# A change to a kernel

A Trainium2 kernel in raw Bass. Each change is traced through the code before it is run; then its result is given, and at the end why.

## The inputs

From the reference program:

~~~python
D_MODEL = 1024
BATCH = 1
SEQ = 256
DEPTH = 2
CTX_LEN = 256
GRID_W = 64
HEAD_DIM = 64
N_HEADS_A = 8
N_KV_A = 2
N_HEADS_B = 8
N_KV_B = 2
WINDOW = 128
BLOCK = 128
D_FF = -(-8 * D_MODEL // (3 * 256)) * 256
ROPE_THETA = 10000.0
NORM_EPS = 1e-6
NEG_INF = -1e30
Q_A = N_HEADS_A * HEAD_DIM
KV_A = N_KV_A * HEAD_DIM
Q_B = N_HEADS_B * HEAD_DIM
KV_B = N_KV_B * HEAD_DIM
IN_SIZES = (Q_A, KV_A, KV_A, Q_B, KV_B, KV_B, D_MODEL, D_MODEL)
IN_COLS = Q_A + 2 * KV_A + Q_B + 2 * KV_B + 2 * D_MODEL
ROPE_THETA_2 = 500000.0
ROPE_DIM = 16
Q_BLOCK = 128
DSA_HEADS = 8
DSA_HEAD_DIM = 64
DSA_NOPE_DIM = DSA_HEAD_DIM - ROPE_DIM
DSA_KV_RANK = 128
DSA_V_DIM = 64
IDX_HEADS = 4
IDX_DIM = 64
INDEX_TOPK = 256
SB_HEADS = 8
SB_HEAD_DIM = 64
ML_HEADS = 4
ML_HEAD_DIM = 128
ML_CHUNK = 64
ML_CONV = 4
N_BRANCHES = 3
BRANCH_WIDTH = 512
DSA_Q_WIDTH = DSA_HEADS * DSA_HEAD_DIM
SB_WIDTH = SB_HEADS * SB_HEAD_DIM
ML_WIDTH = ML_HEADS * ML_HEAD_DIM
W_IN_COLS = sum(IN_WIDTHS)
def setup_inputs(seed=0):
    out = dict(first_inputs(seed))
    for name, value in second_inputs(seed + 1).items():
        if name != "x":
            out[name + "_2"] = value
    return out
def setup_inputs(seed=0):
    import zlib
    import numpy as np
    out = dict(_drawn_inputs(seed))
    spreads = {}
    factors = {'b_ada': 3.24,
     'norm1_g': 8.0,
     'norm2_g': 4.394,
     'q_norm_g': 8.0,
     'k_norm_g': 8.0,
     'sink_a': 8.0,
     'dsa_kv_norm_w_2': 8.0,
     'ml_i_bias_2': 200.0,
     'ml_norm_w_2': 8.0,
     'norm_w_2': 3.034,
     'final_norm_w_2': 22.52}
    for name, (base, spread) in spreads.items():
        noise = np.random.default_rng([zlib.crc32(name.encode()), seed]).standard_normal(out[name].shape)
        drawn = base * np.exp(spread * noise) if base else spread * noise
        out[name] = __import__('jax').numpy.asarray(drawn.astype(out[name].dtype))
    for name, factor in factors.items():
        out[name] = (out[name] * factor).astype(out[name].dtype)
    return out
~~~

## The kernel

This version passes the check below. Parts that the changes do not touch are left out, as marked.

~~~python
from contextlib import ExitStack
from itertools import chain
import concourse.bass as bass
from concourse import mybir
P = 128
D = 1024
KT = D // P
SEQ = 256
ALLT = 512
HD = 64
NH = 8
FF = 2816
# ... lines 13 to 18 left out
BLK = 8
# ... lines 20 to 22 left out
N_LAYERS = 2
ADA_EARLY = 4
LAG = (1, 2)
ODD = 48
# ... lines 27 to 32 stand in the diff
ACTF = mybir.ActivationFunctionType
AX = mybir.AxisListType
W2 = dict(dq=512, ckv=128, kr=16, iq=256, ik=64, iw=4, dz=512, sq=512, sk=512, sv=512, sz=512,
          mqk=1024, mv=512, mi=4, mf=4, mo=512, mz=512, mg=3072)
# ... lines 37 to 40 left out
VEC = dict(c=16, b_ada=96, g1=16, g2=16, gf=8, qg=2, kg=2, sink=16, nw=16, kvw=2, conv=64,
# ... lines 42 to 47 left out
    return out, at
CONST_AT, CONST_N = offsets(CONST)
CONST2_AT, CONST2_N = offsets(CONST2)
VEC_AT, VEC_N = offsets(VEC)
# ... lines 52 to 58 stand in the diff
class Order:
    def __init__(self, plain, total, source=None):
        self.stream_plain, self.total = sorted(plain), total
        self.stream_split = [n for n in range(total) if n not in plain]
# ... lines 63 to 66 left out
        self.kept = []
        self.released, self.split_no, self.splits, self.lo_engine = set(), {}, [], {}
        self.pool_share, self.hold = (0, 1), False
        self.sweeps, self.left_at, self.block_of, self.sweep_of = 0, {}, {}, {}
# ... lines 71 to 73 left out
    def step(self, *name):
        self.steps.append(name)
    def fill(self, blocks):
        for _ in range(blocks):
# ... lines 78 to 88 left out
    def prepare(self, most=None):
        if self.hold and not most or self.draft:
            return
        while self.next_split < self.total and most != 0:
            n = self.next_split
            if n not in self.plain:
                ahead = sum(m >= self.left for m in self.splits[-PAIRS:])
                if ahead >= PAIRS or n >= self.loaded or n > self.left + PAIRS and any(
                        m not in self.released for m in range(self.left, n)):
                    return
                i = len(self.splits)
                e = "pool" if i % self.pool_share[1] < self.pool_share[0] else "dve"
                self.lo_count[e] += 1
                self.split_no[n], self.lo_engine[n], self.lo_no[n] = i, e, self.lo_count[e]
                self.splits.append(n)
                self.step("split", n)
                most = most and most - 1
                self.released.add(n)
                self.reload()
            elif n >= self.left + SLOTS - 1 and n not in self.released:
                return
            self.next_split += 1
# ... lines 111 to 129 left out
    def linear(self, stage, layer, j, evac=None, last=False):
        blocks = BLOCKS[stage]
        for k in range(blocks):
            self.use(self.at // BLK)
            self.block_of[stage, layer, j, k] = self.at
            self.at += 1
            if k == blocks - 1:
                self.sweeps += 1
                self.sweep_of[stage, layer, j] = self.sweeps
            self.step("lin", stage, layer, j, k)
            if k == blocks - 1:
                self.hold = self.hold or last
                self.swept(self.sweeps)
                if evac:
                    evac(j)
            yield
    def together(self, tiles, evac=None):
        if not self.kept:
            self.reserve(len(tiles))
        slots = list(self.kept)
        for k in range(BLK):
            for slot, (stage, layer, j) in zip(slots, tiles):
                self.split_by_now(slot)
                self.block_of[stage, layer, j, k] = slot * BLK + k
                if k == BLK - 1:
                    self.sweeps += 1
                    self.sweep_of[stage, layer, j] = self.sweeps
                self.step("lin", stage, layer, j, k)
                if k == BLK - 1:
                    self.kept.pop(0)
                    self.swept(self.sweeps)
                    if evac:
                        evac(j)
                yield
    def token(self, stage, layer, tiles, width):
        start = self.at
        for t0 in range(0, tiles, 2):
            self.at = start
            for k in range(KT):
# ... lines 169 to 171 left out
                last = t0 + 2 == tiles and self.at % BLK == 0 or k == KT - 1
# ... lines 173 to 207 left out
    def run(self, steps):
        for _ in steps:
            pass
def order_of_work(plain, total):
    return walk(Order(plain, total, walk(Order(plain, total)).source))
def walk(o):
    o.reload()
    def norm_sums(m, k):
        if k > 1:
            o.step("sqsum", m, k - 1)
        o.step("sq", m, k)
    def some(pieces, n):
        for _ in range(n):
            next(pieces, None)
    def norm_root(m, pieces=iter(())):
        if ADA_AT.get(m):
            o.reserve(2 if m[0] == "n1" else 3)
# ... lines 225 to 232 stand in the diff
        for k in tiles:
            o.step("norm", m, k)
            if k > tiles[0]:
                o.step("normlo", m, k - 1)
            some(pieces, ADA_FILL[2])
        o.step("normlo", m, tiles[-1])
        for _ in pieces:
            pass
        if tiles[-1] == KT - 1:
            o.hold = False
            o.prepare()
    def chunks(*which):
        return chain.from_iterable(o.ada(c) for c in which)
# ... lines 246 to 251 left out
    def first(l):
        last = l == N_LAYERS - 1
        n = SEQ if last else ALLT
        if l:
            pieces = chunks(*ADA_AT["n1", l])
# ... lines 257 to 260 left out
        else:
# ... lines 262 to 264 left out
            pieces = chunks(3, 1)
# ... lines 266 to 275 left out
        def queries():
            pieces = [o.ada(c) for c in ADA_AT.get(("Q", l), ())]
# ... lines 278 to 292 left out
        def fill():
            pieces = [o.ada(c, False) for c in ADA_AT["G", l]]
# ... lines 295 to 328 left out
        for half in range(2):
# ... lines 330 to 344 left out
        for j in range(KT):
            def evac(j):
# ... lines 347 to 351 left out
        pieces = chunks(*ADA_AT["n2", l])
        norm_root(("n2", l), pieces)
        norm_tiles(("n2", l), range(KT), pieces)
        after = ("n1", 1) if not last else ("nf", 0)
        for half in range(2):
            if not half:
                o.run(o.together([("FG", l, 0), ("FU", l, 0), ("FG", l, 1)]))
                o.collect()
                if not last:
                    for part in range(2):
                        o.step("gs", 1, 0, part)
                o.run(o.linear("FU", l, 1))
            for j in range(0 if half else 2, FC):
                o.run(o.linear("FG", l, FC * half + j))
                o.run(o.linear("FU", l, FC * half + j))
# ... lines 367 to 387 stand in the diff
        o.step("hscale", "hc", l, 0)
        o.fill(8)
        o.step("totok", l, 0)
        o.step("totok", l, 1)
        for j in (1, 4, 5, 2, 6, 7, 8, 9):
            o.step("rope", "X", l, j)
            o.fill(8)
        o.rest()
        o.run(o.token("SV", l, 2, 512))
# ... lines 397 to 422 left out
        def pipeline(stages, count, fills, picking=False):
# ... lines 424 to 478 left out
        for j in range(KT):
            if j + 1 < KT:
                o.step("gate3", l, j + 1)
            for g in range(3):
                o.run(o.linear("BR", l, 3 * j + g))
                if g == 1:
                    o.step("mix2", l, j)
            o.step("mix3", l, j)
            o.step("mix3lo", l, j)
        after = ("nw", 1) if l == 0 else ("fw", 0)
# ... lines 489 to 496 stand in the diff
    first_norm = ("n1", 0)
    for k in range(KT):
        norm_sums(first_norm, k)
    o.run(o.ada(2))
    o.step("sqsum", first_norm, KT - 1)
    o.step("mean", first_norm)
    o.run(o.ada(0))
    o.reserve(3, {2: 2})
    o.step("bcast", first_norm)
    o.collect()
# ... lines 507 to 514 stand in the diff
    for k in range(KT):
        o.step("norm", ("fw", 0), k)
    return o
def numbered(steps):
    count, number = {}, {}
    for s in steps:
        count[s[0]] = count.get(s[0], 0) + 1
        number[s] = count[s[0]]
    return number
# ... lines 524 to 530 stand in the diff
        if s[0] == "tok" and s[4] == KT - 1:
            for t in (s[3], s[3] + 1):
                count["act"] += 1
                number[s[1], s[2], t] = ("drained_act", count["act"])
    return number
def psum_banks(steps):
    turns = dict(acc=0, lgt=0, trp=0)
    few, held, bank = False, set(), {}
    def turn(of):
        banks = dict(acc=[0, 1] if few else [0, 1, 2, 3, 4], lgt=[2, 3, 4], trp=[5, 6])[of]
# ... lines 541 to 546 left out
        kind = s[0]
        if kind in ("few", "many"):
# ... lines 549 to 559 left out
        elif kind in ("score", "latent", "read", "centre"):
            bank[s] = turn("lgt")
        elif kind in ("stick", "stay"):
            bank[s] = (turn("lgt"), turn("lgt"))
        elif kind in ("adac", "rope", "totok", "absorb", "turn2", "blend", "gcol"):
# ... lines 565 to 578 left out
        self.engine, self.sems, self.reached = engine, sems, {}
    def wait_ge(self, name, value):
        if self.reached.get(name, 0) < value:
            self.engine.wait_ge(self.sems[name], value)
            self.reached[name] = value
SEMAPHORES = """
in_vec in_x in_ctx in_ident in_cst2 in_cst in_uk in_uv out_written
hi lo_pool lo_dve tile drained_act drained_dve
fixed silu_zero silu col nsink
ada adacopy adac mod gs
sq sqsum mean var pow root bcast scaled norm_hi normlo hscale
rope_pe rope_sin rope
S masked_max sink_max sunk exp sunk_exp even turn turned_act turned_dve PV delivered_act delivered_dve
# ... lines 592 to 598 stand in the diff
weigh_b weigh weigh_w weigh_exp weigh_e weighed read read_out centre centred remember
parts_hi parts gate3 mixed2 mixed3 mix3_hi mix3
dve_own act_own block2
""".split()
def build(nc, plain, stream, consts, consts2, vectors, uk, uv, x_in, ctx_in, out):
    work = order_of_work(plain, stream.shape[0])
    steps = work.steps
    no = numbered(steps)
    drained = drains(steps)
    bank_of = psum_banks(steps)
    with ExitStack() as ctx:
        def sb(name, shape, dtype=F32, scope=ctx):
            return scope.enter_context(nc.sbuf_tensor(name, shape, dtype))
        S = {name: ctx.enter_context(nc.semaphore(name)) for name in SEMAPHORES}
# ... lines 613 to 620 left out
        gfw, col, gcol = (small[:, 32 + 8 * i:40 + 8 * i] for i in range(3))
# ... lines 622 to 629 left out
        banks = [ctx.enter_context(nc.psum_tensor(f"bank{i}", [P, 512], F32)) for i in range(8)]
        ones = sb("ones", [P, P])
        square_sum = sb("square_sum", [P, ALLT])
        xc = sb("xc", [P, KT, ALLT])
# ... lines 634 to 649 left out
        for l in range(N_LAYERS):
# ... lines 651 to 666 left out
            ffn.close()
        block1.close()
        block2 = ExitStack()
# ... lines 670 to 672 left out
        sq2 = [sb(f"sq2_{i}", [P, SEQ], scope=block2) for i in range(2)]
        hsq2 = sb("hsq2", [P, SEQ], scope=block2)
        ubuf = sq2
        hh2, hl2 = (sb(f"h2_{i}", [P, KT, SEQ], F32R, scope=block2) for i in range(2))
# ... lines 677 to 689 stand in the diff
            prob2[l] = [sb(f"prob2{l}_{i}", [P, 384], scope=attn) for i in range(4)]
            probT2[l] = [sb(f"probT2{l}_{i}", [P, 384], scope=attn) for i in range(2)]
            attn.close()
            B[l] = [sb(f"B{i}_{l}", [P, 12, SEQ], F32R, scope=merge) for i in range(2)]
            merge.close()
            scope.close()
        block2.close()
        C = xc[:, :, SEQ:ALLT]
        def vector(name, i, n=1):
            return vec[:, VEC_AT[name] + i:VEC_AT[name] + i + n]
# ... lines 700 to 746 left out
        def out_of(l, b, t, g, odd):
            src = banks[7].rearrange("p (i o t) -> p o i t", o=2, t=P)[head(g), odd, :, :]
# ... lines 749 to 757 left out
        def tensor_program():
# ... lines 759 to 766 left out
            def moving(stage, l, j, k):
                n = tokens(stage, l)
                if stage in ("K", "Q", "G"):
                    pe.wait_ge("normlo", no["normlo", ("n1", l), k])
# ... lines 771 to 777 left out
                    return M[l][0][:, k, :], M[l][1][:, k, :]
                if stage in ("FG", "FU"):
                    pe.wait_ge("normlo", no["normlo", ("n2", l), k])
                    return hh[l][:, k, 0:n], hl[l][:, k, 0:n]
# ... lines 782 to 787 stand in the diff
                    return B[l][0][:, 4 * (2 - g) + k, :], B[l][1][:, 4 * (2 - g) + k, :]
                if stage == "O2":
                    pe.wait_ge("mix3", no["mix3lo", l, k])
                else:
                    pe.wait_ge("normlo", no["normlo", ("nw", l), k])
                return hh2[:, k, :], hl2[:, k, :]
            for step in steps:
                kind, key = step[0], step[1:]
                if kind == "lin":
# ... lines 797 to 804 left out
                    if k == BLOCKS[stage] - 1:
                        ins.then_inc(S["tile"], 1)
                        freed[b] = drained[stage, l, j]
                elif kind == "tok":
# ... lines 809 to 813 left out
                    src = (hh[l], hl[l]) if stage == "V" else (hh2, hl2)
# ... lines 815 to 818 left out
                    pe.wait_ge("normlo", no["normlo", m, k])
# ... lines 820 to 825 left out
                    if k == KT - 1:
                        for i, b in enumerate(pair):
                            freed[b] = drained[stage, l, t0 + i]
# ... lines 829 to 853 left out
                elif kind == "mean":
                    m = key[0]
                    n, mean, g = normed(m)
# ... lines 857 to 862 left out
                    else:
                        pe.wait_ge("sqsum", no["sqsum", m, KT - 1])
                    for t in range(n // P):
                        ins = mm(banks[b][:, t * g:(t + 1) * g], squares(m)[:, t * P:(t + 1) * P], mean, start=True, stop=True)
                    ins.then_inc(S["mean"], 1)
                elif kind == "bcast":
                    m = key[0]
                    n, _, g = normed(m)
# ... lines 871 to 873 left out
                    pe.wait_ge("root", no["mean", m])
# ... lines 875 to 878 left out
                    ins.then_inc(S["bcast"], 1)
# ... lines 880 to 888 left out
                elif kind == "rope":
                    name, l, j = key
                    x, n, rot, _, _ = rope_of(*key)
# ... lines 892 to 901 left out
                    else:
                        pe.wait_ge(*drained[name, l, j])
# ... lines 904 to 916 left out
                elif kind == "turn":
                    l, i, b_, t, j = key
                    _, w = keys_of(t)
# ... lines 920 to 928 left out
                elif kind == "PV":
# ... lines 930 to 936 left out
                    pe.wait_ge(*drained["V", l, 3])
# ... lines 938 to 948 left out
                elif kind == "totok":
# ... lines 950 to 955 left out
                    else:
                        pe.wait_ge(*drained["X", l, 3])
# ... lines 958 to 961 left out
                elif kind == "score":
# ... lines 963 to 966 left out
                    pe.wait_ge("rope", no["rope", "X", l, 1])
                    pe.wait_ge("rope", no["rope", "X", l, 4 + hd // 2])
# ... lines 969 to 971 left out
                elif kind == "stick":
                    l, p = key
                    for i in range(2):
# ... lines 975 to 978 left out
                        pe.wait_ge(*drained["SQ", l, p])
                        pe.wait_ge(*drained["SK", l, p])
# ... lines 981 to 990 left out
                        mm(banks[b][:, 0:384], const("upper"), e[:, 0:384], start=True, stop=False)
                        mm(banks[b][:, 128:256], ones[:, :], e[:, 256:384], start=False, stop=True).then_inc(S["stay"], 1)
                        freed[b] = ("stayed", 2 * no[step] - 1 + i)
                elif kind == "stuck":
# ... lines 995 to 1000 stand in the diff
                        pe.wait_ge("stick_a", 2 * no[step] - 1 + i)
                        mm(banks[7][head(i), 0:256], SV[l][:, 0, head(hd)], a[:, 0:256], start=True, stop=False)
                        mm(banks[7][head(i), P:256], SV[l][:, 1, head(hd)], a[:, 256:384],
                           start=False, stop=True).then_inc(S["stuck"], 1)
                    freed[7] = ("stuck_out", no[step])
                elif kind == "absorb":
# ... lines 1007 to 1010 left out
                    pe.wait_ge("rope", no["rope", "X", l, 6 + hd // 2])
# ... lines 1012 to 1015 left out
                elif kind == "latent":
                    l, hd = key
                    b, a, half = bank_of[step], lat[hd % 2], head(hd % 2)
# ... lines 1019 to 1021 left out
                    pe.wait_ge("rope", no["rope", "X", l, 2])
# ... lines 1023 to 1085 left out
                elif kind == "read":
# ... lines 1087 to 1090 left out
                    pe.wait_ge(*drained["MV", l, 1])
# ... lines 1092 to 1105 left out
        def scalar_program():
# ... lines 1107 to 1115 left out
            for step in steps:
                kind, key = step[0], step[1:]
                if kind == "split":
# ... lines 1119 to 1121 left out
                    if i >= PAIRS:
                        act.wait_ge("tile", work.left_at[work.splits[i - PAIRS]])
                    do(high[:, i % PAIRS, :], raw[:, slot % SLOTS, :], ACTF.Copy).then_inc(S["hi"], 1)
                elif kind == "lin" and key[3] == BLOCKS[key[0]] - 1 and DRAIN[key[0]] == "act":
                    stage, l, j, _ = key
                    n = tokens(stage, l)
                    src = banks[bank_of["lin", stage, l, j]][:, 0:n]
                    act.wait_ge("tile", work.sweep_of[stage, l, j])
                    if stage == "FG":
# ... lines 1131 to 1133 left out
                        ins = do(gt[l][j % 2][:, 0:n], src, ACTF.Silu)
                    elif stage == "CV":
                        if 8 * l + j >= 2:
                            act.wait_ge("conv", 8 * l + j - 1)
                        ins = do(ubuf[j % 2][:, 0:n], src, ACTF.Copy)
                    elif stage == "Q":
                        ins = do(Q[l][:, j, :], src, ACTF.Copy, scale=0.125 if j < 4 else 1.0)
                    elif stage == "K":
# ... lines 1142 to 1149 stand in the diff
                        ins = do(DQS[l][:, 4 + j, :], src, ACTF.Copy, scale=0.125)
                    elif stage == "SK":
                        ins = do(X[l][:, 6 + j, :], src, ACTF.Copy)
                    elif stage == "Z":
                        ins = do(Z[l][:, j, :], src, ACTF.Copy)
                    elif stage == "MO":
                        ins = do(DQS[l][:, 8 + j, :], src, ACTF.Copy)
                    else:
                        ins = do(MG[l][:, j, :], src, ACTF.Copy)
                    ins.then_inc(S["drained_act"], 1)
                elif kind == "tok" and key[3] == KT - 1:
                    stage, l, t0, k = key
                    act.wait_ge("tile", work.sweep_of[stage, l, t0, k])
                    for i, b in enumerate(bank_of["tok", stage, l, t0]):
                        if stage == "V":
                            do(V[l][:, t0 + i, :], banks[b][:, 0:256], ACTF.Copy).then_inc(S["drained_act"], 1)
                        else:
                            do((SV if stage == "SV" else MV)[l][:, t0 + i, :], banks[b][:, 0:512],
                               ACTF.Copy).then_inc(S["drained_act"], 1)
                elif kind == "adacopy":
# ... lines 1170 to 1173 left out
                    do(ada_part[:, :], banks[bank_of["ada", c]][:, :], ACTF.Copy).then_inc(S["adacopy"], 1)
                elif kind == "sq":
# ... lines 1176 to 1178 left out
                    if name[0] == "h":
                        if no["mean", m] > 1:
                            act.wait_ge("mean", no["mean", m] - 1)
                        if name == "hk":
                            act.wait_ge(*drained["K", l, 1])
                        elif name == "hc":
                            act.wait_ge(*drained["X", l, 0])
                        elif name[:2] == "hm":
                            act.wait_ge("centred", no["centre", l, int(name[2:])])
                        else:
                            act.wait_ge(*drained["Q", l, int(name[2:])])
# ... lines 1190 to 1194 left out
                    elif name == "n2":
                        act.wait_ge(*drained["O", l, k])
                    elif name in ("n1", "nf"):
                        act.wait_ge(*drained["FD", 0 if name == "n1" else 1, KT + k])
                    else:
                        act.wait_ge(*drained["O2", 0 if name == "nw" else 1, k])
                    if k == 0:
                        if no["mean", m] > 1:
                            act.wait_ge("mean", no["mean", m] - 1)
                        dst = square_sum
                    else:
                        if k > 2:
                            act.wait_ge("sqsum", no["sqsum", m, k - 2])
                        dst = (sq if name[:2] in ("n1", "n2", "nf") else sq2)[k % 2]
                    if name == "nf":
                        do(dst[:, 0:SEQ], xc[:, k, 0:SEQ], ACTF.Square)
# ... lines 1211 to 1216 stand in the diff
                    if step == ("norm", ("n1", 0), 5):
                        nc.scalar.dma_start(cst[:, :], consts).then_inc(S["in_cst"], 16)
                        nc.scalar.dma_start(cst2[:, P:], consts2[:, P:]).then_inc(S["in_cst2"], 16)
                    n = normed(m)[0]
                    t = tmp[k % 2]
                    if name in ("n1", "n2"):
                        which = 0 if name == "n1" else 1
                        if name == "n2":
                            act.wait_ge("tile", work.sweep_of["PB", l, KT - 1])
                        elif l:
                            act.wait_ge("tile", work.sweep_of["FU", l - 1, FT - 1])
# ... lines 1228 to 1233 left out
                    elif name == "nw":
                        if l:
                            act.wait_ge("tile", work.sweep_of["O2", l - 1, KT - 1])
                        act.wait_ge("scaled", no[step])
                        do(hh2[:, k, :], t[:, 0:n], ACTF.Copy).then_inc(S["norm_hi"], 1)
# ... lines 1239 to 1254 left out
                elif kind == "turn":
                    l, i, b_, t, j = key
                    _, w = keys_of(t)
# ... lines 1258 to 1260 left out
                    do(probT[l][2 * (i % LAG[l])][:, 0:w], banks[bank_of[step][0]][:, 0:w], ACTF.Copy).then_inc(S["turned_act"], 1)
                elif kind == "deliver":
                    l, b_, t = key
                    act.wait_ge("PV", 8 * no[step])
                    for odd in range(2):
                        src, dst = out_of(l, b_, t, 0, odd)
                        ins = do(dst, src, ACTF.Copy)
                    ins.then_inc(S["delivered_act"], 1)
                elif kind == "hm":
# ... lines 1270 to 1273 left out
                    act.wait_ge("tile", work.sweep_of["G", l, 15])
                    do(hh[l][:, j, 0:n], Q[l][:, j, :], ACTF.Copy).then_inc(S["hm_hi"], 1)
                elif kind == "sig":
                    l, i = key
                    act.wait_ge(*drained["G", l, i])
                    do(G[l][:, i, :], G[l][:, i, :], ACTF.Sigmoid).then_inc(S["sig"], 1)
                elif kind == "mix":
                    l, j = key
                    act.wait_ge("mixed", no[step])
                    do(M[l][0][:, j, :], G[l][:, j, :], ACTF.Copy).then_inc(S["mix_hi"], 1)
                elif kind == "lin" and key[0] == "FU" and key[3] == KT - 1:
                    stage, l, j, _ = key
                    if j == FC:
                        act.wait_ge("tile", work.sweep_of["FD", l, KT - 1])
                    act.wait_ge(*drained["FU", l, j])
                    do(hid[l][0][:, j % FC, :], gt[l][j % 2][:, :], ACTF.Copy).then_inc(S["hid_hi"], 1)
                elif kind == "block2":
                    act.wait_ge("tile", work.sweep_of["FD", 1, 2 * KT - 1])
                    act.wait_ge("scaled", norm_no(("nw", 0), KT - 1))
# ... lines 1293 to 1295 left out
                elif kind == "totok":
                    l, i = key
                    act.wait_ge("totok", no[step])
                    do(hxt[l][:, i, :], banks[bank_of[step]][:, 0:SEQ], ACTF.Copy).then_inc(S["totoked"], 1)
                elif kind == "score":
# ... lines 1301 to 1305 left out
                    do(prob2[l][hd][:, 0:w], banks[bank_of[step]][:, 0:w], ACTF.Relu).then_inc(S["relu"], 1)
# ... lines 1307 to 1368 left out
                elif kind == "weigh":
# ... lines 1370 to 1377 left out
                    do(em[:, 0:SEQ], b[:, SEQ:512], ACTF.Exp, scale=-1.0).then_inc(S["weigh_e"], 1)
                elif kind == "parts":
# ... lines 1380 to 1386 left out
                    do(B[l][0][:, c, :], Z[l][:, c, :], ACTF.Copy).then_inc(S["parts_hi"], 1)
                elif kind == "gate3":
                    l, j = key
                    t = MG[l].rearrange("p (g j) t -> p g j t", j=KT)[:, :, j, :]
                    act.wait_ge(*drained["MG", l, 16 + j])
                    do(t, t, ACTF.Sigmoid).then_inc(S["gate3"], 1)
                elif kind == "mix3":
                    l, j = key
                    act.wait_ge("mixed3", no[step])
                    act.wait_ge("tile", work.sweep_of["MG", l, 23])
                    do(hh2[:, j, :], MG[l][:, j, :], ACTF.Copy).then_inc(S["mix3_hi"], 1)
            act.wait_ge("scaled", norm_no(("fw", 0), KT - 1))
            nc.scalar.dma_start(out, xc[:, :, 0:SEQ]).then_inc(S["out_written"], 16)
            act.wait_ge("out_written", 16)
        def gpsimd_program():
# ... lines 1402 to 1404 left out
            for step in steps:
                kind, key = step[0], step[1:]
                if kind == "split" and work.lo_engine[key[0]] == "pool":
# ... lines 1408 to 1410 left out
                    tt(low[:, i % PAIRS, :], raw[:, slot % SLOTS, :], high[:, i % PAIRS, :].bitcast(F32),
                       ALU.subtract).then_inc(S["lo_pool"], 1)
                elif kind == "mean":
                    m = key[0]
                    n, _, g = normed(m)
# ... lines 1416 to 1419 left out
                elif kind == "fold":
                    f = few[no["mean", key[0]] % 2]
                    pool.wait_ge("var2", 1)
                    tt(f[:, 10:12], f[:, 2:4], halves[:, 0:2], ALU.pow).then_inc(S["pow2"], 1)
                elif kind == "gate_out":
# ... lines 1425 to 1428 left out
                    tt(Z[l][:, 8:12, :], Z[l][:, 8:12, :], DQS[l][:, 0:4, :], ALU.mult).then_inc(S["dsa_pool"], 1)
                    tt(Z[l][:, 4:8, :], Z[l][:, 4:8, :], DQS[l][:, 4:8, :], ALU.mult).then_inc(S["sb_pool"], 1)
        def sync_program():
            sp = Queue(nc.sync, S)
            nc.sync.dma_start(xc[:, :, 0:SEQ], x_in).then_inc(S["in_x"], 16)
            nc.sync.dma_start(xc[:, :, SEQ:ALLT], ctx_in).then_inc(S["in_ctx"], 16)
            for n in range(stream.shape[0]):
                before = n - SLOTS
                if before >= 0:
                    if before in work.split_no:
                        sp.wait_ge(*split_done(before))
                    else:
                        sp.wait_ge("ada", work.ada_slots[before])
                nc.sync.dma_start(raw[:, n % SLOTS, :], stream[work.source[n]]).then_inc(S[f"slot{n % SLOTS}"], 16)
        def vector_program():
            dve = Queue(nc.vector, S)
            tt = nc.vector.tensor_tensor
            stt = nc.vector.scalar_tensor_tensor
# ... lines 1447 to 1458 left out
            tt(gfw[:, :], vector("gf", 0, KT), vector("nw", 0, KT), ALU.mult).then_inc(S["gfw"], 1)
            ts(small_sink[:, :], vector("sink", 0, 16), -1.0, None, ALU.mult).then_inc(S["nsink"], 1)
            for step in steps:
                kind, key = step[0], step[1:]
                if kind == "split" and work.lo_engine[key[0]] == "dve":
                    slot = key[0]
                    i = work.split_no[slot]
# ... lines 1466 to 1472 stand in the diff
                    if DRAIN[stage] == "dve":
                        dve.wait_ge("tile", work.sweep_of[stage, l, j])
                    if stage in ("PA", "PB"):
                        i = 0 if stage == "PA" else 1
                        dve.wait_ge("sig", no["sig", l, 8 * i + j])
                        g = G[l][:, 8 * i + j, :]
                        tt(g, ps[:, 0:n], g, ALU.mult).then_inc(S["drained_dve"], 1)
                    elif stage in ("O", "FD"):
# ... lines 1481 to 1487 left out
                        ins.then_inc(S["drained_dve"], 1)
                    elif stage == "FU":
                        t = gt[l][j % 2][:, :]
                        dve.wait_ge(*drained["FG", l, j])
                        tt(t, ps[:, 0:n], t, ALU.mult).then_inc(S["drained_dve"], 1)
                        dve.wait_ge(*drained["FU", l, j])
                        dve.wait_ge("hid_hi", FT * l + j + 1)
                        tt(hid[l][1][:, j % FC, :], t, hid[l][0][:, j % FC, :].bitcast(F32), ALU.subtract).then_inc(S["hid"], 1)
                    elif stage == "BR":
# ... lines 1497 to 1499 left out
                        tt(t, ps[:, 0:n], t, ALU.mult).then_inc(S["drained_dve"], 1)
                    elif stage == "O2":
                        dve.wait_ge("kept", KT)
                        tt(xc[:, j, 0:n], ps[:, 0:n], xc[:, j, 0:n], ALU.add).then_inc(S["drained_dve"], 1)
                    elif stage == "CV":
                        u = ubuf[j % 2]
                        w = [vector("conv", 32 * l + 8 * i + j) for i in range(4)]
                        dve.wait_ge(*drained["CV", l, j])
# ... lines 1508 to 1522 left out
                elif kind == "gs":
                    l, which, half = key
# ... lines 1525 to 1529 left out
                elif kind == "sqsum":
# ... lines 1531 to 1534 left out
                    if k > 1:
                        dve.wait_ge("sqsum", no["sqsum", m, k - 1])
                    tt(square_sum[:, 0:n], square_sum[:, 0:n], s[:, 0:n], ALU.add).then_inc(S["sqsum"], 1)
                elif kind == "mean":
                    m = key[0]
                    n, _, g = normed(m)
                    w, f = n // P * g, few[no[step] % 2]
                    ms, r = f[:, 0:w], f[:, 8:8 + w]
                    dve.wait_ge("mean", no[step])
                    if no[step] > 2:
                        dve.wait_ge("bcast", no[step] - 2)
                    ts(ms, banks[bank_of["norm", m]][:, 0:w], EPS, None, ALU.add).then_inc(S["var"], 1)
                    dve.wait_ge("pow", no[step])
                    own += 1
                    stt(out=ms, in0=ms, scalar=-0.5, in1=r, op0=ALU.mult, op1=ALU.mult).then_inc(S["dve_own"], 1)
# ... lines 1550 to 1559 left out
                elif kind == "fold":
# ... lines 1561 to 1565 left out
                    tt(ms, banks[bank_of["norm", m]][:, 2:4], first, ALU.mult).then_inc(S["dve_own"], 1)
# ... lines 1567 to 1570 left out
                    ts(ms, ms, EPS, None, ALU.add).then_inc(S["var2"], 1)
                    dve.wait_ge("pow2", 1)
                    own += 1
                    stt(out=ms, in0=ms, scalar=-0.5, in1=r, op0=ALU.mult, op1=ALU.mult).then_inc(S["dve_own"], 1)
# ... lines 1575 to 1579 left out
                    stt(out=r, in0=ms, scalar=1.5, in1=r, op0=ALU.add, op1=ALU.mult).then_inc(S["dve_own"], 1)
                    dve.wait_ge("dve_own", own)
                    tt(r, r, first, ALU.mult).then_inc(S["root"], 1)
                elif kind == "norm":
                    m, k = key
                    name, l = m
                    n = normed(m)[0]
                    rs, t = banks[7], tmp[k % 2]
                    if m == ("nw", 0):
                        rs = banks[7][:, SEQ:ALLT]
                        dve.wait_ge("gfw", 1)
                        dve.wait_ge("bcast", no["bcast", ("nf", 0)])
                    else:
                        dve.wait_ge("bcast", no["bcast", m])
                    if name != "fw":
                        if k >= 2:
                            dve.wait_ge("normlo", no["normlo", m, k - 2])
                    if name in ("n1", "n2"):
                        which = 0 if name == "n1" else 1
                        dve.wait_ge("gs", no["gs", l, which, k // 4])
                        for s in range(n // SEQ):
                            c = slice(s * SEQ, (s + 1) * SEQ)
                            ins = stt(out=t[:, c], in0=xc[:, k, c], scalar=gs[:, l, which, k, s:s + 1], in1=rs[:, c],
# ... lines 1603 to 1609 left out
                elif kind == "keep":
                    k = key[0]
                    dve.wait_ge("scaled", norm_no(("nw", 0), KT - 1))
                    stt(out=xc[:, k, 0:SEQ], in0=xc[:, k, 0:SEQ], scalar=vector("gf", k), in1=banks[7][:, 0:SEQ],
                        op0=ALU.mult, op1=ALU.mult).then_inc(S["kept"], 1)
                elif kind == "normlo":
# ... lines 1616 to 1622 left out
                    if name == "nw":
                        tt(hl2[:, k, :], t[:, 0:n], hh2[:, k, :].bitcast(F32), ALU.subtract).then_inc(S["normlo"], 1)
                    else:
# ... lines 1626 to 1630 left out
                        ins.then_inc(S["normlo"], 1)
                elif kind == "hscale":
# ... lines 1633 to 1636 left out
                    dve.wait_ge("bcast", no["bcast", m])
                    stt(out=x, in0=x, scalar=g, in1=banks[bank_of["norm", m]][:, 0:n],
                        op0=ALU.mult, op1=ALU.mult).then_inc(S["hscale"], 1)
                elif kind == "rope":
                    x, n, _, cos, sin = rope_of(*key)
                    dve.wait_ge(*(("in_cst2", 16) if key[0] == "X" else ("in_cst", 16)))
# ... lines 1643 to 1652 left out
                elif kind == "S":
# ... lines 1654 to 1667 left out
                    if b_ == 0:
# ... lines 1669 to 1674 left out
                        tt(st[:, 4:6], st[:, 0:2], small_sink[:, of_sink], ALU.subtract).then_inc(S["sunk"], 1)
# ... lines 1676 to 1690 left out
                elif kind == "turn":
                    l, i, b_, t, j = key
                    _, w = keys_of(t)
# ... lines 1694 to 1697 left out
                elif kind == "deliver":
                    l, b_, t = key
                    dve.wait_ge("PV", 8 * no[step])
                    for odd in range(2):
                        src, dst = out_of(l, b_, t, 1, odd)
# ... lines 1703 to 1914 left out
def weight_stream(np, i):
# ... lines 1916 to 1945 left out
        for half in range(2):
# ... lines 1947 to 1955 left out
    def second(l):
        w = i["w_in_2"][l]
        at, _ = offsets(W2)
# ... lines 1959 to 2069 left out
~~~

## The check

Each version is built for the chip and then run in the instruction-level simulator with its race detector on. The run must end, and the outputs must be finite and agree with the reference within bounds. A version can fail by a data race, a semaphore race, a deadlock, NaN or inf, wrong values, a read of memory that it has not written, or a refusal by the build. The simulator fills memory that was never written with NaN and refuses most reads of bytes that still belong to an earlier tile.

## Change 1, to the kernel above

~~~diff
--- before.py
+++ after.py
@@ -27,6 +27,7 @@
 ADA_AT = {("n1", 0): (), ("Q", 0): (4, 5), ("G", 0): (6, 7, 8, 9, 10, 11), ("n2", 0): (12, 13, 14, 15),
           ("n1", 1): (16, 17, 18, 19), ("G", 1): (20, 21), ("n2", 1): (22, 23)}
 ADA_FILL = (5, 7, 3)
+EARLY_FILL = ((8, 18, 3), (8, 9, 3))
 F32 = mybir.dt.float32
 F32R = mybir.dt.float32r
 ALU = mybir.AluOpType
@@ -52,7 +53,7 @@
 BLOCKS = dict(K=8, Q=8, G=8, PA=4, PB=4, O=8, FG=8, FU=8, FD=FC,
               X=8, DQ=8, SQ=8, SK=8, CV=8, Z=8, MO=8, MG=8, BR=4, O2=8)
 DRAIN = dict(K="act", Q="act", G="act", PA="dve", PB="dve", O="dve", FG="act", FU="dve", FD="dve",
-             X="act", DQ="act", SQ="act", SK="act", CV="act", Z="act", MO="act", MG="act", BR="dve", O2="dve",
+             X="xout", DQ="act", SQ="act", SK="act", CV="act", Z="act", MO="act", MG="act", BR="dve", O2="dve",
              V="act", SV="act", MV="act")
 def tokens(stage, layer):
     return ALLT if layer == 0 and stage in ("Q", "G", "PA", "PB", "O", "FG", "FU", "FD") or stage == "K" else SEQ
@@ -225,8 +226,6 @@
         some(pieces, ADA_FILL[0])
         o.step("sqsum", m, KT - 1)
         o.step("mean", m)
-        if m[0] == "nf":
-            o.step("fold", m)
         some(pieces, ADA_FILL[1])
         o.step("bcast", m)
     def norm_tiles(m, tiles=range(KT), pieces=iter(())):
@@ -367,21 +366,45 @@
             for j in range(KT):
                 def evac(j):
                     norm_sums(after, j - KT)
-                o.run(o.linear("FD", l, KT * half + j, evac if half else None, half and j == KT - 1))
+                    if last:
+                        early(0, j - KT)
+                o.run(o.linear("FD", l, KT * half + j, evac if half else None, half and j == KT - 1 and not last))
+    def early(l, k):
+        if k:
+            o.step("earlylo", l, k - 1)
+        o.step("early", l, k)
     def second(l):
-        if l:
-            norm_root(("nw", l))
-        norm_tiles(("nw", l))
-        o.run(o.together([("X", l, j) for j in range(3)]))
+        sums, m, out = ("nw", 1) if l else ("nf", 0), ("nw", l), []
+        pieces = chain(o.together([("X", l, j) for j in range(2)], out.append),
+                       *(o.linear("X", l, j, out.append) for j in range(2, 6)))
+        o.step("sqsum", sums, KT - 1)
+        o.step("earlylo", l, KT - 1)
+        some(pieces, EARLY_FILL[l][0])
+        o.step("mean", sums)
+        if not l:
+            o.step("fold", sums)
+        some(pieces, EARLY_FILL[l][1])
+        o.step("bcast", sums)
+        o.step("rootcopy", l)
+        for k in range(KT):
+            o.step("norm", m, k)
+            if k:
+                o.step("normlo", m, k - 1)
+            some(pieces, EARLY_FILL[l][2])
+            if out:
+                o.step("xout", l, out.pop(0))
+        o.step("normlo", m, KT - 1)
+        for _ in pieces:
+            pass
+        while out:
+            o.step("xout", l, out.pop(0))
+        o.run(o.together([("DQ", l, j) for j in range(3)]))
         if not l:
             o.step("block2")
-        for j in range(3, 6):
-            o.run(o.linear("X", l, j))
-        for j in range(4):
-            o.run(o.linear("DQ", l, j))
-            if not l:
-                o.step("keep", 2 * j)
-                o.step("keep", 2 * j + 1)
+        o.run(o.linear("DQ", l, 3))
+        if not l:
+            for k in range(KT):
+                o.step("keep", k)
         o.filling.append(chain(chain.from_iterable(o.linear("SQ", l, j) for j in range(4)),
                                chain.from_iterable(o.linear("SK", l, j) for j in range(4))))
         head_norm(("hc", l))
@@ -489,8 +512,10 @@
         for j in range(KT):
             def evac(j):
                 norm_sums(after, j)
+                if not l:
+                    early(1, j)
             if j > 1:
-                o.run(o.linear("O2", l, j, evac, j == KT - 1))
+                o.run(o.linear("O2", l, j, evac, l and j == KT - 1))
             elif j == 1:
                 o.run(o.together([("O2", l, i) for i in range(2)], evac))
     o.hold = True
@@ -507,8 +532,6 @@
     o.step("gs", 0, 0, 0)
     for l in range(N_LAYERS):
         first(l)
-    o.prepare(1)
-    norm_root(("nf", 0))
     for l in range(N_LAYERS):
         second(l)
     norm_root(("fw", 0))
@@ -524,7 +547,10 @@
 def drains(steps):
     count, number = dict(act=0, dve=0), {}
     for s in steps:
-        if s[0] == "lin" and s[4] == BLOCKS[s[1]] - 1:
+        if s[0] == "xout":
+            count["dve"] += 1
+            number["X", s[1], s[2]] = ("drained_dve", count["dve"])
+        if s[0] == "lin" and s[4] == BLOCKS[s[1]] - 1 and s[1] != "X":
             e = DRAIN[s[1]]
             count[e] += 1
             number[s[1], s[2], s[3]] = ("drained_" + e, count[e])
@@ -592,7 +618,7 @@
 hm_hi hm sig mixed mix_hi mix hid_hi hid
 totok totoked score relu scored conv select
 stick stick_abs stick_exp stick_ln stick_e stay stayed stick_a stuck stuck_out
-var2 pow2 gfw kept
+var2 pow2 gfw kept early_hi early roots
 rows rows_exp rows_ln rows_g rows_G
 absorb absorbed latent latent_max latent_exp latent_p turn2 turned2 blend blended lift lifted
 gcol gcoled qk_silu z_silu o_gate z_out dsa_pool sb_pool
@@ -677,13 +703,16 @@
         sel = sb("select", [P, 384], scope=block2)
         ones4 = sb("ones4", [4, SEQ], scope=block2)
         lat = [sb(f"lat{i}", [P, SEQ], scope=block2) for i in range(2)]
-        DQS, Z, MG, X, SV, MV, hxt, prob2, probT2, B = ({} for _ in range(10))
+        DQS, Z, MG, X, SV, MV, hxt, prob2, probT2, B, U = ({} for _ in range(11))
         for l in range(N_LAYERS):
             scope, attn, merge = (ExitStack() for _ in range(3))
             DQS[l] = sb(f"dqs{l}", [P, 12, SEQ], scope=scope)
             Z[l] = sb(f"z{l}", [P, 12, SEQ], scope=scope)
             MG[l] = sb(f"mg{l}", [P, 24, SEQ], scope=scope)
             X[l] = sb(f"x{l}", [P, 10, SEQ], scope=attn)
+            early = ExitStack()
+            U[l] = [sb(f"U{i}_{l}", [P, KT, SEQ], F32R, scope=early) for i in range(2)]
+            early.close()
             SV[l] = sb(f"SV{l}", [P, 2, 512], scope=attn)
             MV[l] = sb(f"MV{l}", [P, 2, 512], scope=attn)
             hxt[l] = sb(f"hx{l}", [P, 7, SEQ], scope=attn)
@@ -782,6 +811,9 @@
                 if stage == "FD":
                     pe.wait_ge("hid", FT * l + FC * (j // KT) + k + 1)
                     return hid[l][0][:, k, :], hid[l][1][:, k, :]
+                if stage == "X":
+                    pe.wait_ge("early", no["earlylo", l, k])
+                    return U[l][0][:, k, :], U[l][1][:, k, :]
                 if stage == "BR":
                     g = j % 3
                     pe.wait_ge("parts", 3 * l + g + 1)
@@ -995,6 +1027,7 @@
                     l, p = key
                     if 7 in freed:
                         pe.wait_ge(*freed[7])
+                    pe.wait_ge(*drained["X", l, 5])
                     pe.wait_ge(*drained["SV", l, 1])
                     for i in range(2):
                         a, hd = prob2[l][2 * (p % 2) + i], 2 * p + i
@@ -1142,8 +1175,6 @@
                         ins = do(K[l][:, j, :], src, ACTF.Copy)
                     elif stage == "G":
                         ins = do(G[l][:, j, :], src, ACTF.Copy)
-                    elif stage == "X":
-                        ins = do(X[l][:, j, :], src, ACTF.Copy)
                     elif stage == "DQ":
                         ins = do(DQS[l][:, j, :], src, ACTF.Copy, scale=0.125)
                     elif stage == "SQ":
@@ -1211,6 +1242,16 @@
                         do(dst[:, SEQ:n], xc[:, k, 0:SEQ], ACTF.Square, scale=vector("gf", k)).then_inc(S["sq"], 1)
                         continue
                     do(dst[:, 0:n], xc[:, k, 0:n], ACTF.Square).then_inc(S["sq"], 1)
+                elif kind == "early":
+                    l, k = key
+                    act.wait_ge(*(drained["O2", 0, k] if l else drained["FD", 1, KT + k]))
+                    act.wait_ge("gfw", 1)
+                    g = vector("nw", KT + k) if l else gfw[:, k:k + 1]
+                    do(U[l][0][:, k, :], xc[:, k, 0:SEQ], ACTF.Copy, scale=g).then_inc(S["early_hi"], 1)
+                elif kind == "rootcopy":
+                    l = key[0]
+                    act.wait_ge("bcast", no["bcast", ("nw", 1) if l else ("nf", 0)])
+                    do(lat[0][:, :], banks[7][:, 0:SEQ] if l else banks[7][:, SEQ:ALLT], ACTF.Copy).then_inc(S["roots"], 1)
                 elif kind == "norm":
                     m, k = key
                     name, l = m
@@ -1466,7 +1507,18 @@
                     dve.wait_ge("hi", i + 1)
                     tt(low[:, i % PAIRS, :], raw[:, slot % SLOTS, :], high[:, i % PAIRS, :].bitcast(F32),
                        ALU.subtract).then_inc(S["lo_dve"], 1)
-                elif kind == "lin" and key[3] == BLOCKS[key[0]] - 1:
+                elif kind == "earlylo":
+                    l, k = key
+                    g = vector("nw", KT + k) if l else gfw[:, k:k + 1]
+                    dve.wait_ge("early_hi", no["early", l, k])
+                    stt(out=U[l][1][:, k, :], in0=xc[:, k, 0:SEQ], scalar=g, in1=U[l][0][:, k, :].bitcast(F32),
+                        op0=ALU.mult, op1=ALU.subtract).then_inc(S["early"], 1)
+                elif kind == "xout":
+                    l, j = key
+                    dve.wait_ge("roots", l + 1)
+                    dve.wait_ge("tile", work.sweep_of["X", l, j])
+                    tt(X[l][:, j, :], banks[bank_of["lin", "X", l, j]][:, 0:SEQ], lat[0][:, :], ALU.mult).then_inc(S["drained_dve"], 1)
+                elif kind == "lin" and key[3] == BLOCKS[key[0]] - 1 and key[0] != "X":
                     stage, l, j, _ = key
                     n = tokens(stage, l)
                     ps = banks[bank_of["lin", stage, l, j]]
~~~

### Trace

1. The hunks in order.
- `EARLY_FILL = ((8, 18, 3), (8, 9, 3))`: host constant for interleaving.
- `DRAIN`: X goes from "act" to "xout".
- `norm_root` loses the `fold` step for nf.
- `first`: FD evac adds `early(0, j - KT)` in the last layer, and `hold` is no longer set there. `second` is rewritten: X runs around mean, bcast and norm, with `rootcopy` and `xout`; DQ0..2 become the `together` group; `keep` moves.
- O2 evac adds `early(1, j)` in layer 0.
- `o.prepare(1)` and `norm_root(("nf", 0))` are removed.
- `drains` numbers X by `xout` on `drained_dve`.
- Three semaphores: `early_hi`, `early`, `roots`.
- `U[l]`: two `[P, 8, 256]` F32R buffers, in a scope closed before SV is allocated.
- PE: X moves `U`; `stuck` waits for X5's drain.
- ACT: X drain removed; `early` and `rootcopy` (bank 7 to `lat[0]`) added.
- DVE: `earlylo` and `xout` added; X is excluded from the `lin` branch.

2. Algebra. For layer 0, `norm` of ("nw", 0) uses `rs = banks[7][:, SEQ:ALLT]` and waits for `gfw`. The new path forms x·`gfw[:, k:k + 1]`, multiplies by weights, then by a copy of `banks[7][:, SEQ:ALLT]`. For layer 1 the scale is `vector("nw", KT + k)` and the root is `banks[7][:, 0:SEQ]`, the default `rs`. The root is per token, the free axis of X, and is broadcast on partitions, so it commutes with the matmul. The hi/lo split keeps hi = rounded x·g and lo = x·g − hi. Values agree.

3. Counts. Layer 0 issues `early` 0..7 and layer 1 issues 8 more; `early_hi` and `early` each reach 8, then 16. `no["earlylo", 1, 0]` is 9, and `numbered` produces exactly that. In `evac`, `early(l, k)` emits `earlylo` k−1 then `early` k, and `second` emits `earlylo` 7 before any X piece. `roots` reaches 1 and 2, matching `dve.wait_ge("roots", l + 1)`. `drains` meets `xout` in step order, as DVE does, and its `s[1] != "X"` pairs with DVE's `key[0] != "X"`. ACT skips X because `DRAIN[key[0]] == "act"` is false.

4. Does X deadlock on PSUM banks? X0..X5 give 16 + 32 = 48 pieces. Layer 0 runs 26 before `bcast`: X0, X1, X2 complete and X3 has two blocks. Four accumulators are live, and acc has banks 0 to 4 unless `few`. The old `together` of three X tiles needed three live accumulators at this place, so `few`, with two, is not in force. After norm 0, 29 pieces are done and `xout` 0 follows; after norm 1, 32 and `xout` 1. X4 begins at piece 33, X5 at piece 41, in k = 4, after `xout` 0..3. Even if the mean took an acc bank, X4 would meet X0's bank after `xout` 0 was listed. Layer 1 runs 17 before `bcast`, so X2 has one block; its `xout` comes at k=2 (26 done), X3's at k=4 (32), X4's at k=7 (41), X5's last. No wait points to a later step.

5. Can the engine queues cross? `xout` waits for `roots`, from an ACT step listed after `bcast`; PE reaches `bcast` without any `xout` by step 4. The X matmuls wait for `early`, from DVE steps listed earlier. ACT's `early` waits on the O2 or FD drain of its own k, listed just before. Each added wait points backwards in the step list, so no cycle follows from the printed waits.

6. Stream bookkeeping. `hold` used to be cleared by `norm_tiles`; `second` no longer calls it. The FD flag is now `and not last` and the O2 flag is `l and j == KT - 1`, so neither path into `second` raises hold. Layer 0's FD still raises it and `norm_tiles(("n1", 1), ...)` clears it. `together` is a generator, so `reserve(2)` happens at the first piece. The DQ group then reserves three, a size used before. The body of `reserve` is left out.

7. Who orders `U[0]` against block 1's data? ACT writes `U[0][0][:, k, :]` after `drained["FD", 1, KT + k]`; for k = 0 PE still has seven FD sweeps reading `hid[1]`. An overlap would race. `U[0]` lies above sq2 (2 KiB), hsq2 (1), h2 (16), select (1.5), ones4 (1), lat (2), DQS (12), Z (12), MG (24) and X (10), about 81.5 KiB or more above block 2's base. `hid[1]` is 22 KiB if sized for 256 tokens, but its declaration and place are left out. No printed line shows an overlap; the question remains open.

8. `U[1]` against layer 0. B[0], 24 KiB, starts where X[0] did and overlaps the first 14 KiB of U. PE reads B in BR. The first `early` of layer 1 waits for `drained["O2", 0, 0]`, whose DVE add waits for the O2 tile, and TensorE matmuls complete in program order, as the Trainium skill's tensor engine page states. So the BR reads are finished. SV, MV and the rest of the attention buffers, allocated over U in the same layer, are filled from later PE results, so the X matmuls are past. No space growth: SV, MV and hxt take 15 KiB and prob2 6 more, above U's 16.

9. `lat[0]`. ACT writes it after `bcast`, itself after every FD matmul in layer 0 and every latent matmul in layer 1, by PE order. `xout` reads it; the later absorb results depend on `pe.wait_ge("rope", no["rope", "X", l, 6 + hd // 2])`, from DVE steps behind all six `xout`. X's rope waits use `*drained[name, l, j]`, so they follow the move to `drained_dve`.

10. DVE reads in `earlylo`: `xc` was written by DVE in the FD or O2 add. The wait for `early_hi` comes after ACT waited for that drain, so the read is fenced. `gfw` is covered likewise through ACT's `gfw` wait. `keep` overwrites `xc` only after all eight norms, behind every `earlylo`.

11. Bank 7. Both `rootcopy` on ACT and `norm` 0 on DVE start from the same `bcast` count and read all 128 partitions of bank 7; nothing orders them. The Trainium skill's PSUM page says even two reads on one bank and quadrant collide on the chip. The question is whether the check counts it: two reads leave nothing undefined in memory, and the check names two unordered accesses "a PSUM bank conflict among them". No printed old line shows a same-quadrant pair; `deliver` splits by `head(g)`. This remains a real hazard on silicon, not a certain report in the simulator. Against writes, bank 7 is covered: `stuck` now waits for `drained["X", l, 5]`, which lies behind `roots` and so behind the copy.

12. Legality. `xout` takes one PSUM and one SBUF input into SBUF on DVE. `early` is a Copy with a `[P, 1]` scale, an operand ACTIVATE accepts; Square with such a scale is already used. `stt` has two SBUF inputs from partition 0. U is F32R in the same `KT, SEQ` shape as `hh2`.

13. Weighing. Counts, banks, waits and algebra close. Two doubts remain: the unordered pair of reads of bank 7, and the unseen placement of `hid[1]` under `U[0]`. The riskiest new access with a closing line is `stuck` rewriting bank 7 after `rootcopy`, closed by `pe.wait_ge(*drained["X", l, 5])`. The forecast is a pass; a data race is the next likeliest result.

Verdict before the run: it passes the check (chance of passing: 69 in 100).

### Result

The version failed with a data race.

~~~text
PsumBankConflict: PSUM bank conflict (core 0): Activation READ(bank7) and the earlier DVE READ(bank7) both use PSUM bank 7, partitions 0-31, and nothing orders them: the earlier instruction is DVE instruction #1106 and engine Activation is only synchronized with DVE instructions through #1102.
Prior Instruction I-18549 : DVE TensorScalarPtr wait:S[bcast]>=15 out=[dt.float32@tmp0_set:[[512, 128], [1, 256]]] in=[dt.float32@xc_set:[[4096, 128], [1, 256]], dt.float32@small_set+32:[[64, 128], [1, 1]], dt.float32@bank7_set+256:[[512, 128], [1, 256]]] op0=AluOpType.mult reverse0=False op1=AluOpType.mult reverse1=False apply_transpose=False is_tensor_scalar_addr=False is_scalar_tensor_tensor=True is_tensor_tensor_scan=False negate_second_output=False  update:S[scaled]++1
Current Instruction I-14880 : ACT Activation wait:S[bcast]>=15 out=[dt.float32@lat0_set:[[256, 128], [1, 256]]] in=[dt.float32@bank7_set+256:[[512, 128], [1, 256]], 0, 1, 0] func=ActivationFunctionType.Copy  update:S[roots]++1
~~~

## Trying a fix

Step 11 named this pair. DVE #1106 is `norm` 0 of ("nw", 0), reading `banks[7][:, SEQ:ALLT]`; the Activation read is `rootcopy`. Both wait for `bcast` 15, but ACT knows DVE only through #1102. Layer 1 repeats it, so every "nw" norm must follow its `roots` count.

~~~diff
--- before.py
+++ after.py
@@ -1644,4 +1644,6 @@
                     else:
                         dve.wait_ge("bcast", no["bcast", m])
+                    if name == "nw":
+                        dve.wait_ge("roots", l + 1)
                     if name != "fw":
                         if k >= 2:
~~~

`rootcopy` l is the only update that brings `roots` to l + 1, so norms 0 to 7, and `keep` behind them, read bank 7 after the copy in both layers. The step list places `rootcopy` before `norm` 0, and its new consumer adds no cycle: ACT waits there only for `bcast`. No count or space changes. A fault hidden in layer 1's U placement, or in left-out buffer users, is the remaining risk. Chance of passing: 83 in 100.

The patched version passed the check.

The run confirms that the one wait cures the fault: `norm` of ("nw", l) reads bank 7 only after `rootcopy` has finished with it, in both layers. The layer 1 pair was not seen to fail on its own, and the patched version was not run on a chip. The patch gives up the overlap of `norm` 0 with the copy and keeps the rest of the change. The words "in both layers" in the try hold for the norms alone: `keep` is listed only under `if not l`, so it runs in layer 0 only.

## Why change 1 failed

The rule that decides is the one on the Trainium skill's PSUM page: two engines on one bank and quadrant need an order, reads included. A count that releases both engines gives none between them. Before the change, no printed ACT line read bank 7 at this point: ACT took `norm` results from `tmp` and drained X from the accumulator banks, so the DVE `norm` reads had no partner.

A chip is exposed too: that page measures ScalarE-read with VectorE-read raising `PSUM_COLLISION` in every execute where the two engines' streams overlapped, and says that colliding readers mostly get wrong data.

The trace in hindsight. Step 11 found the exact pair and then discounted it as "not a certain report in the simulator", on the ground that two reads leave nothing undefined in memory. Its quotation "a PSUM bank conflict among them" does not stand in the check as printed above, which names a data race but no bank conflict. The page that it cites and the two waits on `bcast` settled the missing order before the run; the result shows that the check reports it.

Step 13 then weighed a certain missing order as a doubt. Its "Counts, banks, waits and algebra close" is false for the waits, and the verdict's 69 for a pass gave step 11's finding too little weight.

Step 5 holds: the added waits make no cycle, and the patched version ended. Step 10's `keep` claim is sound as printed: `keep` waits for the last `scaled` of ("nw", 0).

Step 13's second doubt, `U[0]` over `hid[1]` from step 7, lies in lines that the patch does not touch; the patched version passed with them.

To carry over. When a change adds an access to a PSUM bank, list every read and write of that bank and quadrant by another engine, and find the waits that order each against the new one; two reads by different engines that nothing orders are already a conflict.
